# A change to a kernel

A Trainium2 kernel in Tile. Each change is traced through the code before it is run; then its result is given, and at the end why.

## The inputs

From the reference program:

~~~python
D_MODEL = 1024
BATCH = 1
SEQ = 256
DEPTH = 2
CTX_LEN = 256
GRID_W = 64
HEAD_DIM = 64
ROPE_BASE = 10000.0
EPS = 1e-6
BLOCK = 128
DIFF_HEADS = D_MODEL // (2 * HEAD_DIM)
DIFF_V_DIM = 2 * HEAD_DIM
HY_WIDTH = D_MODEL
HY_BANDS = 16
HY_EMB_DIM = 1 + 2 * HY_BANDS
HY_FF = 64
HY_FAST_DECAY = 0.3
HY_SLOW_DECAY = 1.5
HY_TARGET = 1e-2
SHORT_CONV = 3
SWA_Q_HEADS = D_MODEL // HEAD_DIM
SWA_KV_HEADS = 4
SWA_GROUP = SWA_Q_HEADS // SWA_KV_HEADS
WINDOW = 128
N_BRANCH = 3
N_EXPERTS = 16
D_EXPERT = 1024
CAPACITY_FACTOR = 2
IN_WIDTHS = (DIFF_HEADS * 2 * HEAD_DIM, DIFF_HEADS * 2 * HEAD_DIM, DIFF_HEADS * DIFF_V_DIM,
             3 * HY_WIDTH, SWA_Q_HEADS * HEAD_DIM, SWA_KV_HEADS * HEAD_DIM, SWA_KV_HEADS * HEAD_DIM,
             N_BRANCH * D_MODEL)
D_IN = sum(IN_WIDTHS)
kernel_name = "hybrid_diffattn_hyena_swa_ecmoe_dit"
_drawn_inputs = setup_inputs
def setup_inputs(seed: int = 0) -> dict:
    key = jax.random.key(seed)
    ks = jax.random.split(key, 28)
    D, L = D_MODEL, DEPTH
    def nrm(k, shape, s):
        return jax.random.normal(k, shape, jnp.float32) * s
    return {
        'x': nrm(ks[0], (BATCH, SEQ, D), 1.0),
        'c': nrm(ks[1], (BATCH, D), 1.0),
        'ctx': nrm(ks[2], (BATCH, CTX_LEN, D), 1.0),
        'c_ctx': nrm(ks[3], (D,), 1.0),
        'w_mod': nrm(ks[4], (L, D, 6 * D), 0.5 * D ** -0.5),
        'b_mod': nrm(ks[5], (L, 6 * D), 0.02),
        'norm1_g': 1.0 + nrm(ks[6], (L, D), 0.02),
        'norm2_g': 1.0 + nrm(ks[7], (L, D), 0.02),
        'w_in': nrm(ks[8], (L, D, D_IN), D ** -0.5),
        'diff_lambda': nrm(ks[9], (L, 4, HEAD_DIM), 0.1),
        'diff_subln_g': 1.0 + nrm(ks[10], (L, DIFF_V_DIM), 0.02),
        'hy_conv_w': nrm(ks[11], (L, SHORT_CONV, 3 * HY_WIDTH), SHORT_CONV ** -0.5),
        'hy_conv_b': nrm(ks[12], (L, 3 * HY_WIDTH), 0.02),
        'hy_ff_w1': nrm(ks[13], (L, HY_EMB_DIM, HY_FF), HY_EMB_DIM ** -0.5),
        'hy_ff_b1': nrm(ks[14], (L, HY_FF), 0.02),
        'hy_ff_w2': nrm(ks[15], (L, HY_FF, HY_FF), HY_FF ** -0.5),
        'hy_ff_b2': nrm(ks[16], (L, HY_FF), 0.02),
        'hy_ff_w3': nrm(ks[17], (L, HY_FF, 2 * HY_WIDTH), HY_FF ** -0.5),
        'hy_sin_freq': 1.0 + nrm(ks[18], (L, HY_FF), 0.02),
        'hy_bias': nrm(ks[19], (L, HY_WIDTH), 1.0),
        'swa_sink': nrm(ks[20], (L, SWA_Q_HEADS), 0.5),
        'w_branch': nrm(ks[21], (L, N_BRANCH, D, D), D ** -0.5),
        'w_out': nrm(ks[22], (L, D, D), D ** -0.5),
        'router_w': nrm(ks[23], (L, D, N_EXPERTS), D ** -0.5),
        'moe_w1': nrm(ks[24], (L, N_EXPERTS, D, D_EXPERT), D ** -0.5),
        'moe_w3': nrm(ks[25], (L, N_EXPERTS, D, D_EXPERT), D ** -0.5),
        'moe_w2': nrm(ks[26], (L, N_EXPERTS, D_EXPERT, D), D_EXPERT ** -0.5),
        'final_g': 1.0 + nrm(ks[27], (D,), 0.02),
    }
def setup_inputs(seed=0):
    import zlib
    import numpy as np
    out = dict(_drawn_inputs(seed))
    spreads = {}
    factors = {'norm1_g': 4.652,
     'norm2_g': 6.616,
     'diff_lambda': 6.986,
     'diff_subln_g': 64.0,
     'hy_conv_b': 4.914,
     'hy_ff_b1': 8.0,
     'hy_ff_b2': 8.0,
     'hy_sin_freq': 8.0,
     'swa_sink': 8.0,
     'final_g': 9.661}
    for name, (base, spread) in spreads.items():
        noise = np.random.default_rng([zlib.crc32(name.encode()), seed]).standard_normal(out[name].shape)
        drawn = base * np.exp(spread * noise) if base else spread * noise
        out[name] = __import__('jax').numpy.asarray(drawn.astype(out[name].dtype))
    for name, factor in factors.items():
        out[name] = (out[name] * factor).astype(out[name].dtype)
    return out
~~~

## The kernel

This version passes the check below. Parts that the changes do not touch are left out, as marked.

~~~python
import math
from collections import deque
from contextlib import ExitStack
import numpy as np
import concourse.bass as bass
import concourse.tile as tile
from concourse import mybir
from concourse._compat import with_exitstack
F32 = mybir.dt.float32
F32R = mybir.dt.float32r
BF = mybir.dt.bfloat16
I32 = mybir.dt.int32
AF = mybir.ActivationFunctionType
OP = mybir.AluOpType
AX = mybir.AxisListType
D = 1024
KT = 8
T = 256
L = 2
NE = 16
# ... lines 21 to 32 left out
def constants():
    f = np.float32
    ident = np.eye(128, dtype=f)
    tok = np.arange(T)
    row = (tok // GRID_W).astype(f)
# ... lines 38 to 54 left out
    fc, fs = np.cos(t[:, None] * w[None, :]), np.sin(t[:, None] * w[None, :])
# ... lines 56 to 61 left out
    emb = np.concatenate([tl.astype(np.float64), np.cos(a), -np.sin(a)], axis=-1).T.astype(f)
    dl = np.abs(np.linspace(math.log(1e-2) / 0.3, math.log(1e-2) / 1.5, D, dtype=f))
    dec = np.exp((-tl * dl).astype(np.float64)).astype(f)
# ... lines 65 to 72 left out
    def alloc(self, task=None):
# ... lines 74 to 81 left out
        self.arena, self.task, self.slab, self.i = arena, task, slab, i
# ... lines 83 to 101 left out
class Background:
    def __init__(self, width=4, rate=0.8):
        self.wait, self.live = deque(), deque()
        self.width, self.rate = width, rate
        self.credit = 0.0
        self.now = 0.0
        self.arena = Arena()
    def add(self, group, gen, need=0):
        self.wait.append(Task(group, gen, need))
# ... lines 111 to 118 left out
    def step(self, t):
        t0 = self.now
# ... lines 121 to 131 left out
    def pump(self, ns):
        self.credit = min(self.credit + ns * self.rate, 3000.0)
        self.start()
        if self.credit > 0:
            for t in self.live:
                if t.ready <= self.now:
                    self.step(t)
                    break
# ... lines 140 to 143 left out
    def drain(self, group):
        while any(t.group == group for t in (*self.live, *self.wait)):
            self.force()
# ... lines 147 to 149 left out
class Kernel:
    def __init__(self, ctx, tc, A, out, dbg=None, layers=L, stop=None):
        self.tc, self.nc, self.A, self.out, self.dbg = tc, tc.nc, A, out, dbg or {}
        self.layers, self.stop = layers, stop
        self.cnt = 0
        self.one = ctx.enter_context(tc.tile_pool(name="one", bufs=1))
# ... lines 156 to 159 left out
        self.bg = Background()
        self.Y, self.K = {}, {}
        self.flip = 0
    def sb(self, tag, shape, dt=F32, name="w"):
        self.cnt += 1
        return self.pool.tile(shape, dt, name=f"{name}_{self.cnt}", tag=tag, bufs=BUFS[tag])
    def keep(self, shape, dt=F32, name="k"):
        self.cnt += 1
        return self.one.tile(shape, dt, name=f"{name}_{self.cnt}")
    def bank(self, shape, tag="b"):
        self.cnt += 1
        return self.ps.tile(shape, F32, name=f"p_{self.cnt}", tag=tag, bufs={"b": 5, "d": 2, "m": 1}[tag])
    def tiny(self, n, dt=F32):
        return self.sb("t", [128, n], dt, "t")
    def mm(self, out, lhsT, rhs, start, stop, tiles=1):
        n = int(np.prod(out.shape[1:]))
        self.bg.now += max(56.0, n * (1.67 if lhsT.dtype == F32 else 0.42)) / tiles
        self.nc.tensor.matmul(out, lhsT=lhsT, rhs=rhs, start=start, stop=stop, skip_group_check=tiles > 1)
    def mm3(self, out, a, b, start, stop):
# ... lines 179 to 181 left out
        self.mm(out, al, bh, False, stop)
    def tr(self, out, in_):
        n = in_.shape[0]
        self.bg.now += 119.0
        self.nc.tensor.transpose(out, in_, self.ident[:n, :n])
    def acopy(self, out, in_, scale=1.0):
        self.nc.scalar.activation(out, in_, AF.Copy, scale=scale)
    def vcopy(self, out, in_):
        self.nc.vector.tensor_copy(out, in_)
    def copy(self, out, in_):
        self.flip ^= 1
        (self.acopy if self.flip else self.vcopy)(out, in_)
    def tt(self, out, a, b, op, eng=None):
        (eng or self.nc.vector).tensor_tensor(out=out, in0=a, in1=b, op=op)
    def stt(self, out, in0, scalar, in1, op0, op1):
        self.nc.vector.scalar_tensor_tensor(out=out, in0=in0, scalar=scalar, in1=in1, op0=op0, op1=op1)
# ... lines 198 to 203 left out
    def split(self, hi, lo, src, eng=None):
        self.acopy(hi, src)
        self.tt(lo, src, hi.bitcast(F32), OP.subtract, eng)
# ... lines 207 to 209 left out
    def rsqrt(self, out, ssum, n, inv):
# ... lines 211 to 220 left out
        for i in range(4):
# ... lines 222 to 225 left out
            self.stt(o, a, 1.5, y, OP.add, OP.mult)
            y = o
    def setup(self):
        nc, A = self.nc, self.A
        self.cst = self.keep([128, 672], name="cst")
        nc.scalar.dma_start(self.cst, A["cst"])
        self.ident = self.cst[:, 0:128]
# ... lines 233 to 235 left out
        cc = self.sb("a2", [16, 128], name="cc")
        nc.scalar.dma_start(cc[0:8], A["c"].rearrange("b (k p) -> (b k) p", p=128))
        nc.scalar.dma_start(cc[8:16], A["c_ctx"].rearrange("(k p) -> k p", p=128))
        xt = self.sb("a16", [128, 4, D], name="xtok")
        for i in range(2):
            nc.sync.dma_start(xt[:, i, :], A["x"][0, i * 128:(i + 1) * 128, :])
        for i in range(2):
            nc.sync.dma_start(xt[:, 2 + i, :], A["ctx"][0, i * 128:(i + 1) * 128, :])
        self.modc = [self.keep([128, 6, KT, 2], name=f"mod{l}") for l in range(L)]
        self.mod_raw = {}
        for i in range(4):
            t = self.sb("a16", [128, 2, 2 * D], name="wm0")
            nc.sync.dma_start(t, A["w_mod"][0].rearrange("(k p) n -> p k n", p=128)[:, 2 * i:2 * i + 2, 0:2 * D])
            for k in range(2):
                for v in range(2):
                    self.mod_raw[0, v, 2 * i + k] = t[:, k, v * D:(v + 1) * D]
        rows = []
        for l in range(L):
            ra = self.sb("a2", [128, 128], name="ra")
            rb = self.sb("a2", [128, 128], name="rb")
            r = 0
            for src in (A["b_mod"][l], A["norm1_g"][l], A["norm2_g"][l], A["hy_bias"][l], A["hy_conv_b"][l],
                        A["diff_subln_g"][l], A["final_g"]):
# ... lines 259 to 262 left out
            nc.scalar.dma_start(rb[0:72], A["hy_conv_w"][l].rearrange("j (k p) -> (j k) p", p=128))
            rows.append((ra, rb, r))
        lamr = self.sb("a2", [128, 512], name="lamr")
        nc.scalar.dma_start(lamr, A["diff_lambda"].rearrange("l a d -> (l a d)").partition_broadcast(128))
        self.sink = self.keep([128, 32], name="sink")
        self.nsink = self.keep([128, 32], name="nsink")
        nc.scalar.dma_start(self.sink, A["swa_sink"].rearrange("l h -> (l h)").partition_broadcast(128))
        hyr = self.sb("a1", [6, 64], name="hyr")
        for l in range(L):
            for j, n in enumerate(("hy_sin_freq", "hy_ff_b1", "hy_ff_b2")):
                nc.scalar.dma_start(hyr[l * 3 + j:l * 3 + j + 1], A[n][l:l + 1])
        self.wr = self.keep([128, L, KT, NE], name="wr")
        for l in range(L):
            nc.scalar.dma_start(self.wr[:, l], A["router_w"][l].rearrange("(k p) e -> p k e", p=128))
        st2 = self.sb("a4", [128, 640], name="st2")
        nc.scalar.dma_start(st2, A["cst2"])
        self.ones = self.keep([128, 128], name="ones")
        nc.vector.memset(self.ones, 1.0)
# ... lines 281 to 283 left out
        self.tr(p, cc)
        cT, th = self.tiny(16), self.tiny(16)
        self.vcopy(cT, p)
        nc.scalar.activation(th, cT, AF.Tanh, scale=0.5)
        self.stt(cT, th, 1.0, cT, OP.add, OP.mult)
# ... lines 289 to 292 left out
        xT = self.sb("a16", [128, KT, 512], name="xT")
        pss = self.bank([128, 4], "m")
        for k in range(KT):
            p = self.bank([128, 512])
            for i in range(4):
                self.tr(p[:, i * 128:(i + 1) * 128], xt[:, i, k * 128:(k + 1) * 128])
            self.copy(xT[:, k, :], p)
            self.sq_add(pss, xT[:, k, :], k, 4)
        self.xT = xT
        rinv = self.tiny(4)
        self.rsqrt(rinv, pss, 4, 1.0 / D)
        rb = self.bcast_rows(rinv, 4)
        self.spill = self.dram.tile([128, KT, 512], F32, name="spill")
        nc.gpsimd.dma_start(self.spill, xT)
        self.ts(self.nsink, self.sink, -1.0, None, OP.mult)
        self.tri = self.keep([128, 128], BF, name="tri")
        self.vcopy(self.tri, st2[:, 0:128])
        self.mask = self.keep([128, 2, 256], BF, name="mask")
        self.vcopy(self.mask.rearrange("p a b -> p (a b)"), st2[:, 128:640])
        self.identb = self.keep([128, 128], BF, name="identb")
        self.vcopy(self.identb, self.ident)
        self.prm = []
        for l in range(L):
            ra, rb_, r = rows[l]
            p = self.bank([128, 256])
            self.tr(p[:, 0:r], ra[0:r])
            self.tr(p[:, 128:200], rb_[0:72])
            q = self.keep([128, 200], name="prm")
            self.vcopy(q[:, 0:r], p[:, 0:r])
            self.vcopy(q[:, 128:200], p[:, 128:200])
# ... lines 323 to 326 left out
        self.tr(p[0:64, 0:6], hyr)
        self.hyc = self.keep([64, 6], name="hyc")
        self.vcopy(self.hyc, p[0:64, 0:6])
        lv = lamr.rearrange("p (l a d) -> p l a d", l=L, a=4)
        pr = self.sb("a2", [128, L, 2, 64], name="pr")
        self.tt(pr, lv[:, :, 0:4:2, :], lv[:, :, 1:4:2, :], OP.mult)
        sm = self.tiny(4)
        nc.vector.reduce_sum(sm.rearrange("p (l a) -> p l a", l=L), pr, axis=AX.X)
        ex = self.tiny(4)
        nc.scalar.activation(ex, sm, AF.Exp)
        self.nlam = self.keep([128, L], name="nlam")
        self.gsub = self.keep([128, L], name="gsub")
        for l in range(L):
            li = 0.8 - 0.6 * math.exp(-0.3 * l)
            self.stt(self.nlam[:, l:l + 1], ex[:, 2 * l + 1:2 * l + 2], -li, ex[:, 2 * l:2 * l + 1], OP.add, OP.subtract)
            self.ts(self.gsub[:, l:l + 1], self.prm[l]["subg"], 1.0 - li, None, OP.mult)
# ... lines 343 to 349 stand in the diff
    def sq_add(self, pss, x, k, nt):
        sq = self.sb("a2", [128, nt * 128], name="sq")
        self.nc.scalar.activation(sq, x, AF.Square)
        for i in range(nt):
            self.mm(pss[:, i:i + 1], sq[:, i * 128:(i + 1) * 128], self.ones[:, 0:1], k == 0 and i == 0, k == KT - 1 and i == nt - 1)
    def bcast_rows(self, r, nt):
        p = self.bank([128, nt * 128])
        for i in range(nt):
            dg = self.sb("a1", [128, 128], name="dg")
            self.ts(dg, self.ident, r[:, i:i + 1], None, OP.mult)
            self.mm(p[:, i * 128:(i + 1) * 128], self.ones, dg, True, True)
        rb = self.sb("a2", [128, nt * 128], name="rb")
        self.vcopy(rb, p)
        return rb
    def mod_load(self, l, v, k):
# ... lines 365 to 381 stand in the diff
            yield 2000.0
        p = self.bank([128, 2, 4, 32])
        for i in range(2):
            self.tr(p[:, i].rearrange("p c j -> p (c j)"), m[:, i * 128:(i + 1) * 128])
        o = self.modc[l][:, v].rearrange("p (c i) s -> p c i s", i=2)
        b = self.prm[l]["bmod"][:, v * 8:(v + 1) * 8].rearrange("p (c i) -> p c i", i=2)
        for i in range(2):
            self.tt(o[:, :, i, :], p[:, i, :, 0:2], b[:, :, i, None].to_broadcast([128, 4, 2]), OP.add)
        yield 0.0
    def mod_G(self, l, v):
        g = self.prm[l]["n1" if v == 1 else "n2"]
# ... lines 393 to 400 stand in the diff
                self.router_prep(0)
            if (l, v) == (1, 4):
                self.router_prep(1)
    def router_prep(self, l):
        if l == 0:
            self.gw, self.cr = {}, {}
        ns = 2 if l < L - 1 else 1
        gw = self.keep([128, ns, KT, NE], name="gw")
        cr = self.keep([128, ns, NE], name="cr")
        p = self.bank([128, ns, NE])
        for s in range(ns):
            self.tt(gw[:, s], self.wr[:, l], self.modc[l][:, 4, :, s:s + 1].to_broadcast([128, KT, NE]), OP.mult)
            for k in range(KT):
                sh = self.sb("a1", [128, 128], name="shb")
                self.ts(sh, self.ones, self.modc[l][:, 3, k, s:s + 1], None, OP.mult)
                self.mm(p[:, s], sh, self.wr[:, l, k, :], k == 0, k == KT - 1)
        self.vcopy(cr, p)
        self.gw[l], self.cr[l] = gw, cr
    def dft_consts(self):
        t = self.sb("a16", [128, 2, 4, 2, 256], F32R, name="dfth")
        for j in range(2):
            raw = self.sb("a4", [128, 2, 2, 256], name="dftr")
# ... lines 423 to 432 stand in the diff
        c1 = 6.28125
        c2 = float((np.array(2 * math.pi - c1, np.float32).view(np.uint32) & np.uint32(0xFFFFF000)).view(np.float32))
        c3 = 2 * math.pi - c1 - c2
# ... lines 436 to 470 stand in the diff
                    p = self.bank([128, W])
                    self.mm(p, z[:, tt * 128:(tt + 1) * 128], w3[:, d, :], True, True)
                    self.tt(h[d][:, tt, :], p, dec[:, tt, :], OP.mult)
# ... lines 474 to 485 stand in the diff
                hs = part(4 + j)
                if j == 0:
                    nc.vector.memset(h[1][0:1, 0, :], 0.0)
                self.tt(hs, h[0], h[1], op)
                hh = self.sb("a2", [128, 2, W], F32R, name="hh")
                hl = self.sb("a2", [128, 2, W], F32R, name="hl")
                self.split(hh, hl, hs)
                yield 3000.0
                dh, dl = self.dft[j]
                for ft in range(2):
                    p = self.bank([128, W])
                    for tt in range(2):
                        sl = slice(ft * 128, (ft + 1) * 128)
                        self.mm3(p, (dh[:, tt, sl], dl[:, tt, sl]), (hh[:, tt], hl[:, tt]), tt == 0, tt == 1)
                    self.tt(K[:, j, ft, c0:c0 + W], p, rn, OP.mult)
                    yield 0.0
        self.K[l] = K
    def make_h(self, rb, l, nt=512):
        hi = self.sb("a16", [128, KT, nt], F32R, name="hhi")
        lo = self.sb("a16", [128, KT, nt], F32R, name="hlo")
        m = self.modc[l]
        for k in range(KT):
            x = self.sb("a2", [128, nt], name="hx")
            self.tt(x, self.xT[:, k, :], rb, OP.mult)
            for s in range(2):
                v = x[:, s * 256:(s + 1) * 256]
                self.nc.scalar.activation(v, v, AF.Identity, bias=m[:, 0, k, s:s + 1], scale=m[:, 1, k, s:s + 1])
            self.split(hi[:, k, :], lo[:, k, :], x, self.nc.gpsimd if k % 2 else None)
# ... lines 514 to 518 left out
    def split_block(self, b):
        b.wh = self.sb("a4", [128, KT, 128], F32R, name="wh")
        b.wl = self.sb("a4", [128, KT, 128], F32R, name="wl")
        self.split(b.wh, b.wl, b.raw, self.nc.gpsimd)
# ... lines 523 to 527 left out
    def run_blocks(self, bl, nl, ahead=2):
        ns = 0
        for j, b in enumerate(bl):
# ... lines 531 to 540 left out
            for k in range(KT):
                t0 = self.bg.now
                self.mm3(p, (b.wh[:, k], b.wl[:, k]), (hi[:, k, 0:b.n], lo[:, k, 0:b.n]), k == 0, k == KT - 1)
                if k < KT - 1:
                    self.bg.pump(self.bg.now - t0)
            b.evac(p)
            self.bg.pump(self.bg.now - t0)
    def rope(self, raw, n=256):
        v = raw[:, 0:n]
        sh = self.sb("a1", [128, n], name="sh")
# ... lines 551 to 554 left out
    def turn(self, w, task):
        n = w.n
        p = self.bank([128, n, 128])
        for i in range(n):
            self.tr(p[:, i], w.ap[:, i * 128:(i + 1) * 128])
        w.drop()
        o = self.bg.arena.alloc(task)
# ... lines 562 to 564 left out
    def diff_task(self, l, h, q, k, vr, nq):
        return lambda task: self.diff_gen(task, l, h, q, k, vr, nq)
    def diff_gen(self, task, l, h, q, k, vr, nq):
        nc = self.nc
        ar = self.bg.arena
        p = self.bank([128, 4, 128])
        for i in range(4):
            self.tr(p[:, i], vr.ap[:, i * 128:(i + 1) * 128])
        vr.drop()
        vs = ar.alloc(task)
        vt = vs.v(4, 128)
        self.vcopy(vt, p)
        yield 2500.0
        y = self.sb("a2", [128, nq, 128], name="yd")
        ss = self.tiny(4)
        def scores(t):
            k0, n = (0, 512) if t < 2 else (256, 256)
            P, sm, nm = [], self.tiny(2), self.tiny(2)
            for m in range(2):
                p = self.bank([128, n])
                r = slice(m * 64, m * 64 + 64)
                self.mm(p, q.ap[r, t * 128:(t + 1) * 128], k.ap[r, k0:k0 + n], True, True)
                nc.vector.reduce_max(nm[:, m:m + 1], p, axis=AX.X, negate=True)
                e = ar.alloc(task)
# ... lines 589 to 596 left out
            self.stt(a, b, c, a, OP.mult, OP.add)
# ... lines 598 to 600 left out
        def pv(t, w):
            n, wt = w.n, w.v(w.n, 128)
            p = self.bank([128, 128])
            for i in range(n):
                self.mm(p, wt[:, i], vt[:, 4 - n + i], i == 0, i == n - 1)
            w.drop()
            self.vcopy(y[:, t], p)
            jk = self.sb("a1", [128, 128], name="jk")
            nc.scalar.activation(jk, y[:, t], AF.Square, accum_out=ss[:, t:t + 1])
        w0 = scores(0)
        yield 2500.0
        w1 = scores(1)
        yield 2500.0
        w0 = self.turn(w0, task)
        yield 2500.0
        w1 = self.turn(w1, task)
        pv(0, w0)
        yield 2000.0
        if nq == 4:
            w0 = scores(2)
            pv(1, w1)
            yield 1000.0
            w1 = scores(3)
            yield 4000.0
            w0 = self.turn(w0, task)
            w1 = self.turn(w1, task)
            yield 2500.0
# ... lines 628 to 631 left out
        for z in (q, k, vs):
            z.drop()
        yield 2000.0
        r = self.tiny(4)
        self.rsqrt(r[:, :nq], ss[:, :nq], nq, 1.0 / 128)
        self.tt(y, y, r[:, :nq, None].to_broadcast([128, nq, 128]), OP.mult)
        yield 4000.0
        p = self.bank([128, nq * 128])
        for i in range(nq):
            self.tr(p[:, i * 128:(i + 1) * 128], y[:, i])
        self.acopy(self.Y[l, 0][:, h], p, scale=self.gsub[:, l:l + 1])
        yield 0.0
    def swa_task(self, l, g, m, q, k, t, last):
        return lambda task: self.swa_gen(task, l, g, m, q, k, t, last)
    def swa_gen(self, task, l, g, m, q, k, t, last):
# ... lines 647 to 649 left out
        W = []
# ... lines 651 to 701 left out
    def hyena_gen(self, task, l, c, u3, ns):
# ... lines 703 to 712 left out
        uh = self.sb("a2", [128, 2, ns * 128], F32R, name="uh")
        ul = self.sb("a2", [128, 2, ns * 128], F32R, name="ul")
        pf = p.rearrange("p a s c -> p a (s c)")
# ... lines 716 to 730 left out
        for (ja, jb, op) in ((0, 1, OP.subtract), (1, 0, OP.add)):
            sa, sb = ar.alloc(task), ar.alloc(task)
# ... lines 733 to 736 left out
            yh = self.sb("a2", [128, 2, ns, 128], F32R, name="yh")
            yl = self.sb("a2", [128, 2, ns, 128], F32R, name="yl")
            self.split(yh, yl, a)
# ... lines 740 to 742 left out
        yield 8000.0
# ... lines 744 to 752 left out
        self.stt(uv, uv, self.prm[l]["hyb"][:, c:c + 1], p, OP.mult, OP.add)
# ... lines 754 to 756 left out
        yield 0.0
    def mixer(self, l):
        nc, A = self.nc, self.A
        full = l < L - 1
        nq = 4 if full else 2
        nt = nq * 128
        ns = nq // 2
        bl = []
        win = A["w_in"][l]
# ... lines 766 to 768 left out
        def add(srcs, hl, n, evac, pre=None):
            bl.append(Block(srcs, hl, n, evac, pre))
        def cols(w, c0, n=128):
            return [((slice(0, 128), slice(0, KT), slice(0, n)), w.rearrange("(k p) n -> p k n", p=128)[:, :, c0:c0 + n])]
        def newY(b):
            def f():
                self.Y[l, b] = self.sb("a16", [128, KT, nt], name="Y")
            return f
        def ev_q(key, n, scale):
            def f(p):
                r = self.bg.slot()
                self.acopy(r.ap[:, 0:n], p, scale=scale)
# ... lines 781 to 783 left out
        def pre_hy():
            self.bg.drain("filter")
            newY(1)()
        def pre_diff():
            newY(0)()
            for _ in range(2):
                self.bg.arena.grow(self.sb("a16", [128, 8, 512], name="arena"))
        def hyena_in():
            for c in range(KT):
                for j in range(3):
                    def ev_c(p, c=c, j=j):
                        st["u", j] = self.conv(l, p, j * 8 + c, ns)
                        if j == 2:
                            self.bg.add("hy", self.hyena_task(l, c, [st.pop(("u", i)) for i in range(3)], ns), 4)
                    add(cols(win, O_HY + j * D + c * 128), H, nt, ev_c, pre_hy if c == 0 and j == 0 else None)
        def diff_in():
            for h in range(NH):
                def ev_v(p, h=h):
                    vr = self.bg.slot()
                    self.acopy(vr.ap, p)
                    self.bg.add("diff", self.diff_task(l, h, st.pop("q"), st.pop("k"), vr, nq), 4)
                add(cols(win, O_DQ + h * 128), H, nt, ev_q("q", nt, 0.125), pre_diff if h == 0 else None)
                add(cols(win, O_DK + h * 128), H, 512, ev_q("k", 512, 1.0))
                add(cols(win, O_DV + h * 128), H, 512, ev_v)
        def branch(b, first, group):
            def pre():
                self.bg.drain(group)
                if full:
                    self.yb = tuple(self.sb("a16", [128, KT, nt], F32R, name="yb") for _ in range(2))
                else:
                    t = self.sb("a16", [128, 2, KT, nt], F32R, name="yb")
                    self.yb = (t[:, 0], t[:, 1])
                y = self.Y.pop((l, b))
                for k in range(KT):
                    self.split(self.yb[0][:, k], self.yb[1][:, k], y[:, k], nc.gpsimd if k % 2 else None)
            for j in range(KT):
                def ev_g(p):
                    g = self.bg.slot()
                    nc.scalar.activation(g.ap[:, 0:nt], p, AF.Tanh, scale=0.5)
                    st["g"] = g
                def ev_b(p, j=j):
                    sl = st.pop("g")
                    g = sl.ap[:, 0:nt]
                    if first and j == 0:
                        self.merged = self.sb("a16", [128, KT, nt], name="merged")
                    o = self.merged[:, j]
                    if first:
                        self.stt(o, g, 1.0, p, OP.add, OP.mult)
                    else:
                        self.stt(g, g, 1.0, p, OP.add, OP.mult)
                        self.tt(o, o, g, OP.add, nc.gpsimd)
                    sl.drop()
                add(cols(win, O_GT + b * D + j * 128), H, nt, ev_g, pre if j == 0 else None)
                w = A["w_branch"][l, b]
                if b < 2:
                    srcs = cols(w, j * 128)
                else:
                    v = w.rearrange("(g hh m d) n -> g hh d m n", g=2, hh=2, m=4)
                    srcs = [((slice(hh * 64, hh * 64 + 64), slice(g * 4, g * 4 + 4), slice(0, 128)),
                             v[g, hh][:, :, j * 128:(j + 1) * 128]) for g in range(2) for hh in range(2)]
                add(srcs, lambda: self.yb, nt, ev_b)
        def swa_in():
            for j in range(2):
                def ev_sv(p, j=j):
                    if j == 0:
                        self.svt = [self.sb("a2", [128, 4, 128], name="svt") for _ in range(2)]
                    vr = self.bg.slot()
                    self.acopy(vr.ap, p)
                    q = self.bank([128, 4, 128])
                    for i in range(4):
                        self.tr(q[:, i], vr.ap[:, i * 128:(i + 1) * 128])
                    vr.drop()
                    self.vcopy(self.svt[j], q)
                add(cols(win, O_SV + j * 128), H, 512, ev_sv)
            for g in range(2):
                def ev_sk(p, g=g):
                    r = self.sb("a2", [128, 512], name="sk")
                    self.acopy(r, p)
# ... lines 862 to 864 left out
                for m in range(4):
                    def ev_s(p, g=g, m=m):
                        ev_q("sq", nt, 0.125)(p)
                        q = st.pop("sq")
                        for t in range(nq):
                            self.bg.add("swa", self.swa_task(l, g, m, q, st["sk", g], t, t == nq - 1), 2)
                    add([((slice(0, 128), slice(0, KT), slice(hh * 64, hh * 64 + 64)),
                          cols(win, O_SQ + (g * 8 + hh * 4 + m) * 64, 64)[0][1]) for hh in range(2)], H, nt, ev_s)
# ... lines 873 to 878 left out
        def pre_out():
            if full:
                self.xT = self.sb("a16", [128, KT, 512], name="xT")
                nc.gpsimd.dma_start(self.xT, self.spill)
                self.mg = tuple(self.sb("a16", [128, KT, nt], F32R, name="mg") for _ in range(2))
            else:
                t = self.sb("a16", [128, 2, KT, nt], F32R, name="mg")
                self.mg = (t[:, 0], t[:, 1])
            for k in range(KT):
                hi, lo, m = self.mg[0][:, k], self.mg[1][:, k], self.merged[:, k]
                self.acopy(hi, m, scale=0.5)
                self.stt(lo, m, 0.5, hi.bitcast(F32), OP.mult, OP.subtract)
            self.bg.drain("mod")
# ... lines 892 to 905 stand in the diff
        ns = nq // 2
        M = 32 * ns
        NC = 128 // M
        N = D // NC
        nf = N // 128
        mod = self.modc[l]
        chunks = []
        for e in range(NE):
            for n in ("moe_w1", "moe_w3", "moe_w2"):
                for hf in range(2):
                    chunks.append(A[n][l, e].rearrange("(k p) n -> p k n", p=128)[:, hf * 4:hf * 4 + 4, :])
        self.mw = []
        self.mused = 0
        def fill(room):
            while len(self.mw) < min(len(chunks), self.mused + room):
                t = self.sb("a16", [128, 4, D], name="mw")
# ... lines 922 to 937 stand in the diff
            mb = m3[:, :, :, None].to_broadcast([128, 2, ns, NE])
            self.tt(aff, aff, mb, OP.subtract)
            nc.scalar.activation(aff, aff, AF.Exp)
# ... lines 941 to 952 stand in the diff
                xr = [x2[:, 0], x2[:, 1]]
            todo = [(t, hf) for t in range(nq) for hf in range(2)]
            def xrow():
                t, hf = todo.pop(0)
                p = self.bank([128, 4, 128])
                for k in range(4):
# ... lines 959 to 972 stand in the diff
            for i in range(2):
                self.tr(p[:, i], mk[:, i * 128:(i + 1) * 128])
            mt = self.sb("a1", [128, 2, E2], name="mt")
            mb16 = self.sb("a1", [128, 2, E2], BF, name="mb")
            self.vcopy(mt, p)
            self.vcopy(mb16, p)
            p = self.bank([128, 2, E2])
            self.mm(p[:, 0], self.tri, mb16[:, 0], True, True)
            self.mm(p[:, 1], self.onesb, mb16[:, 0], True, False)
            self.mm(p[:, 1], self.tri, mb16[:, 1], False, True)
            self.stt(mt, p, 1.0, mt, OP.add, OP.mult)
            while todo:
                xrow()
            S = [self.sb("a4", [128, 2, 512], F32R, name="S") for _ in range(ns)]
            xg, sgt, yS = {}, {}, {}
            def select(g):
                for s in range(ns):
                    for i in range(2):
                        o = S[s][:, i, g * 128:(g + 1) * 128].rearrange("p (e c) -> p e c", e=4)
                        self.tt(o, self.iota1[:, None, :].to_broadcast([128, 4, CAP]),
                                mt[:, i, s * NE + g * 4:s * NE + g * 4 + 4, None].to_broadcast([128, 4, CAP]), OP.is_equal)
            def gather(g):
                xg[g] = [self.sb("a4", [128, 4, 4, M], name="xg") for _ in range(2)]
                for k2 in range(4):
                    p = self.bank([128, 2, ns, 128])
                    for kk in range(2):
                        k = k2 * 2 + kk
                        for s in range(ns):
                            for i in range(2):
                                for h in range(2):
                                    self.mm(p[:, kk, s], xr[h][:, s * 2 + i, k * 128:(k + 1) * 128],
                                            S[s][:, i, g * 128:(g + 1) * 128], i == 0 and h == 0, i == 1 and h == 1)
                    for kk in range(2):
                        k = k2 * 2 + kk
                        for s in range(ns):
                            o = xg[g][k // 4][:, k % 4, :, s * 32:s * 32 + 32]
                            v = p[:, kk, s].rearrange("p (e c) -> p e c", e=4)
                            if s == 0:
                                nc.scalar.activation(o, v, AF.Identity, bias=mod[:, 3, k, s:s + 1], scale=mod[:, 4, k, s:s + 1])
                            else:
                                self.ts(o, v, mod[:, 4, k, s:s + 1], mod[:, 3, k, s:s + 1], OP.mult, OP.add)
            def back(g):
                p = self.bank([128, nq, 128])
                for s in range(ns):
                    for i in range(2):
                        sg = self.sb("a1", [128, 4, CAP], name="sg")
                        self.tt(sg, S[s][:, i, g * 128:(g + 1) * 128].bitcast(F32).rearrange("p (e c) -> p e c", e=4),
                                aff[:, i, s, g * 4:g * 4 + 4, None].to_broadcast([128, 4, CAP]), OP.mult)
                        self.tr(p[:, s * 2 + i], sg.rearrange("p e c -> p (e c)"))
                sgt[g] = self.sb("a2", [128, nq, 128], name="sgt")
# ... lines 1023 to 1034 stand in the diff
                    yS[g] = [self.sb("a4", [128, D], name="yS") for _ in range(ns)]
                st = lambda k: xg[g][k // 4][:, k % 4, j, :]
                w = self.mw[6 * e:6 * e + 6]
                a = self.bank([128, N])
                prod(a, st, w[0:2])
                s1 = self.sb("a2", [128, N], name="s1")
                nc.scalar.activation(s1, a, AF.Silu)
                b = self.bank([128, N])
                w = self.mw[6 * e:6 * e + 6]
                prod(b, st, w[2:4])
                self.tt(s1, s1, b, OP.mult)
                p = self.bank([128, nf, 128])
                for f in range(nf):
                    self.tr(p[:, f], s1[:, f * 128:(f + 1) * 128])
                aT = self.sb("a2", [128, nf, 128], name="aT")
                self.vcopy(aT, p)
                y = self.bank([128, N], "d")
                w = self.mw[6 * e:6 * e + 6]
                prod(y, lambda k: aT[:, k % nf, (k // nf) * M:(k // nf + 1) * M], w[4:6])
                for c in range(NC):
                    for s in range(ns):
                        self.copy(yS[g][s][j * 32:(j + 1) * 32, c * N:(c + 1) * N], y[c * M + s * 32:c * M + s * 32 + 32, :])
            def scatter(g):
                for k in range(KT):
                    p = self.bank([128, ns, 256], "d")
                    for s in range(ns):
                        self.mm(p[:, s], yS[g][s][:, k * 128:(k + 1) * 128],
                                sgt[g][:, 2 * s:2 * s + 2].rearrange("p i t -> p (i t)"), True, True)
                        sl = slice(s * 256, s * 256 + 256)
# ... lines 1064 to 1070 stand in the diff
            for g in range(1, 4):
                select(g)
            for e in range(NE):
                if e == NE - 1:
                    self.pss = self.bank([128, 4], "m")
                expert(e)
                g, j = divmod(e, 4)
# ... lines 1078 to 1095 stand in the diff
        self.rsqrt(r, self.pss, 4, 1.0 / D)
        return self.bcast_rows(r, 4)
    def final(self):
        nc = self.nc
        r = self.tiny(2)
        self.rsqrt(r, self.pss[:, 0:2], 2, 1.0 / D)
        for k in range(KT):
            v = self.xT[:, k, 0:256]
            self.acopy(v, v, scale=self.prm[0]["fin"][:, k:k + 1])
        for t in range(2):
            for hf in range(2):
                p = self.bank([128, 512])
                for k in range(4):
                    self.tr(p[:, k * 128:(k + 1) * 128], self.xT[:, hf * 4 + k, t * 128:(t + 1) * 128])
                o = self.sb("a2", [128, 512], name="o")
                if hf:
                    self.acopy(o, p, scale=r[:, t:t + 1])
# ... lines 1113 to 1115 left out
    def run(self):
        self.mod_raw = {}
# ... lines 1118 to 1121 left out
        self.bg.add("mod", lambda task: self.mod_rest())
        for l in range(L):
            fill, body = self.moe(l)
            last = bl[-KT]
            ev = last.evac
            def first(p, ev=ev, fill=fill):
                ev(p)
                fill(4)
# ... lines 1130 to 1132 left out
            if l < L - 1:
# ... lines 1134 to 1139 left out
def backbone(ctx, tc, A, out):
    Kernel(ctx, tc, A, out).run()
_INS = ["x", "c", "ctx", "c_ctx", "w_mod", "b_mod", "norm1_g", "norm2_g", "w_in", "diff_lambda", "diff_subln_g",
        "hy_conv_w", "hy_conv_b", "hy_ff_w1", "hy_ff_b1", "hy_ff_w2", "hy_ff_b2", "hy_ff_w3", "hy_sin_freq",
        "hy_bias", "swa_sink", "w_branch", "w_out", "router_w", "moe_w1", "moe_w3", "moe_w2", "final_g"]
def kernel(**inputs):
    import concourse.bacc as bacc
    from concourse.bass_utils import run_bass_kernel_spmd
    nc = bacc.Bacc("TRN2", target_bir_lowering=False, num_devices=1)
    arrays, A = {}, {}
    for name, a in [(n, inputs[n]) for n in _INS] + list(constants().items()):
        a = np.ascontiguousarray(a)
        arrays[f"in_{name}_dram"] = a
        A[name] = nc.dram_tensor(f"in_{name}_dram", a.shape, mybir.dt.from_np(a.dtype), kind="ExternalInput").ap()
    out = nc.dram_tensor("out_0_dram", (1, T, D), F32, kind="ExternalOutput").ap()
    with tile.TileContext(nc) as tc:
        backbone(tc, A, out)
    r = run_bass_kernel_spmd(nc, [arrays], core_ids=[0])
    return r.results[0]["out_0_dram"]
~~~

## The check

Each version is built for the chip and then run in the instruction-level simulator with its race detector on. The run must end, and the outputs must be finite and agree with the reference within bounds. A version can fail by a data race, a semaphore race, a deadlock, NaN or inf, wrong values, a read of memory that it has not written, or a refusal by the build. The simulator fills memory that was never written with NaN and refuses most reads of bytes that still belong to an earlier tile. Tile gives a tile its slot at its first write; tiles of one tag take their slots in the order in which the code first writes them, while other ready work may be reordered; a deadlock over slots is found when the kernel is built.

## Change 1, to the kernel above

~~~diff
--- before.py
+++ after.py
@@ -343,7 +343,7 @@
         self.dft_consts()
         self.bg.add("filter", lambda task: self.filter(0))
         for v in range(2):
-            for _ in self.mod_vec(0, v, False):
+            for _ in self.mod_vec(0, v, None, False):
                 pass
         self.mod_G(0, 1)
         return rb
@@ -365,17 +365,19 @@
         t = self.sb("a4", [128, D], name="wm")
         self.nc.sync.dma_start(t, self.A["w_mod"][l, k * 128:(k + 1) * 128, v * D:(v + 1) * D])
         self.mod_raw[l, v, k] = t
-    def mod_vec(self, l, v, pause=True):
+    def mod_vec(self, l, v, nxt=None, pause=True):
         acc = self.bank([128, 256], "m")
         for k in range(KT):
-            if (l, v, k) not in self.mod_raw:
-                self.mod_load(l, v, k)
-                yield 4000.0
             w = self.mod_raw.pop((l, v, k))
             for c in range(4):
                 self.mm(acc[c * 32:(c + 1) * 32, :], self.sc[:, k, :], w[:, c * 256:(c + 1) * 256], k == 0, k == KT - 1, 4)
+            if k < KT - 1:
+                if (l, v, k + 1) not in self.mod_raw:
+                    self.mod_load(l, v, k + 1)
+            elif nxt:
+                self.mod_load(*nxt, 0)
             if pause:
-                yield 8000.0
+                yield 5000.0
         m = self.sb("a1", [128, 256], name="mrow")
         self.vcopy(m, acc)
         if pause:
@@ -393,8 +395,11 @@
         m = self.modc[l][:, v]
         self.stt(m, m, 1.0, g[:, :, None].to_broadcast([128, KT, 2]), OP.add, OP.mult)
     def mod_rest(self):
-        for l, v in ((0, 2), (0, 3), (0, 4), (0, 5), (1, 0), (1, 1), (1, 2), (1, 3), (1, 4), (1, 5)):
-            yield from self.mod_vec(l, v)
+        vs = [(0, 2), (0, 3), (0, 4), (0, 5), (1, 0), (1, 1), (1, 2), (1, 3), (1, 4), (1, 5)]
+        self.mod_load(0, 2, 0)
+        yield 3000.0
+        for i, (l, v) in enumerate(vs):
+            yield from self.mod_vec(l, v, vs[i + 1] if i < len(vs) - 1 else None)
             if v in (1, 4):
                 self.mod_G(l, v)
             if (l, v) == (0, 4):
@@ -423,10 +428,8 @@
             self.nc.scalar.dma_start(raw, self.A["dft"][:, 2 * j:2 * j + 2])
             self.split(t[:, 0, 2 * j:2 * j + 2], t[:, 1, 2 * j:2 * j + 2], raw)
         self.dft = [(t[:, 0, j], t[:, 1, j]) for j in range(4)]
-    def sin_layer(self, p, l, j):
+    def sin_layer(self, p, l, j, a, n, z):
         f, b = self.hyc[:, l * 3:l * 3 + 1], self.hyc[:, l * 3 + j:l * 3 + j + 1]
-        a = self.sb("a1", [64, 256], name="arg")
-        n = self.sb("a1", [64, 256], name="rn")
         self.ts(a, p, b, f, OP.add, OP.mult)
         self.ts(n, a, 1.0 / (2.0 * math.pi), MAGIC, OP.mult, OP.add)
         self.ts(n, n, MAGIC, None, OP.subtract)
@@ -436,35 +439,37 @@
         for c in (c1, c2, c3):
             self.stt(a, n, -c, a, OP.mult, OP.add)
         self.ts(a, a, PI_IN, -PI_IN, OP.min, OP.max)
-        z = self.sb("a1", [64, 256], name="z")
         self.nc.scalar.activation(z, a, AF.Sin)
-        return z
     def filter(self, l):
         nc, A = self.nc, self.A
-        emb = self.sb("a1", [33, 256], name="emb")
-        nc.scalar.dma_start(emb, A["emb"])
-        w12 = self.sb("a1", [64, 2, 64], name="w12")
-        nc.scalar.dma_start(w12[0:33, 0], A["hy_ff_w1"][l])
-        nc.scalar.dma_start(w12[:, 1], A["hy_ff_w2"][l])
+        fs = self.sb("a16", [128, 8, 512], name="fs")
+        hs_ = fs.rearrange("p a (b c) -> p (a b) c", b=2)
+        def part(i):
+            return fs[:, i, :].rearrange("p (a c) -> p a c", a=2)
+        emb = hs_[0:33, 10]
+        w12 = hs_[0:64, 15, 0:128].rearrange("p (a c) -> p a c", a=2)
+        arg, rnd, z = hs_[0:64, 12], hs_[0:64, 13], hs_[0:64, 14]
+        W = 256
+        w3, dec = part(0)[0:64], part(1)
+        def load(c0):
+            nc.sync.dma_start(w3, A["hy_ff_w3"][l].rearrange("f (d c) -> f d c", d=2)[:, :, c0:c0 + W])
+            nc.sync.dma_start(dec, A["dec"].rearrange("(a p) c -> p a c", p=128)[:, :, c0:c0 + W])
+        nc.sync.dma_start(emb, A["emb"])
+        nc.sync.dma_start(w12[0:33, 0], A["hy_ff_w1"][l])
+        nc.sync.dma_start(w12[:, 1], A["hy_ff_w2"][l])
+        load(0)
+        yield 3000.0
         p = self.bank([128, 256])
         self.mm(p[0:64], w12[0:33, 0], emb, True, True)
-        z = self.sin_layer(p[0:64], l, 1)
+        self.sin_layer(p[0:64], l, 1, arg, rnd, z)
         yield 7000.0
         p = self.bank([128, 256])
         self.mm(p[0:64], w12[:, 1], z, True, True)
-        z = self.sin_layer(p[0:64], l, 2)
+        self.sin_layer(p[0:64], l, 2, arg, rnd, z)
         yield 7000.0
         K = self.sb("a16", [128, 2, 2, D], name="K")
-        W = 256
-        fs = self.sb("a16", [128, 8, 512], name="fs")
-        def part(i):
-            return fs[:, i, :].rearrange("p (a c) -> p a c", a=2)
         for hf in range(D // W):
             c0 = hf * W
-            w3 = part(0)[0:64]
-            nc.scalar.dma_start(w3, A["hy_ff_w3"][l].rearrange("f (d c) -> f d c", d=2)[:, :, c0:c0 + W])
-            dec = part(1)
-            nc.scalar.dma_start(dec, A["dec"].rearrange("(a p) c -> p a c", p=128)[:, :, c0:c0 + W])
             h = [part(2), part(3)]
             for tt in range(2):
                 for d in range(2):
@@ -474,12 +479,14 @@
                 yield 3000.0
             pn = self.bank([128, W])
             for i, (d, tt) in enumerate(((0, 0), (0, 1), (1, 0), (1, 1))):
-                ab = self.sb("a1", [128, W], name="ab")
+                ab = hs_[:, 12 if i % 2 else 15]
                 nc.scalar.activation(ab, h[d][:, tt, :], AF.Abs)
                 self.mm(pn, self.ones, ab, i == 0, i == 3)
                 if i % 2:
                     yield 2000.0
-            rn = self.sb("a1", [128, W], name="rn")
+            rn = hs_[:, 13]
+            if c0 + W < D:
+                load(c0 + W)
             self.ts(rn, pn, EPS, None, OP.add)
             nc.vector.reciprocal(rn, rn)
             for j, op in enumerate((OP.add, OP.subtract)):
@@ -892,14 +899,27 @@
             assert not self.bg.live and not self.bg.wait
             self.bg.arena = Arena()
             self.pss = self.bank([128, 4], "m")
+            self.plg = self.bank([128, 256])
         for j in range(KT):
             def ev_o(p, j=j):
                 for s in range(ns):
                     sl = slice(s * 256, s * 256 + 256)
                     self.stt(self.xT[:, j, sl], p[:, sl], self.modc[l][:, 2, j, s:s + 1], self.xT[:, j, sl], OP.mult, OP.add)
-                self.sq_add(self.pss, self.xT[:, j, 0:nt], j, nq)
+                self.bg.add("post", lambda task, j=j: self.post(l, j, ns))
             add(cols(A["w_out"][l], j * 128), lambda: self.mg, nt, ev_o, pre_out if j == 0 else None)
         return bl
+    def post(self, l, k, ns):
+        sq = self.sb("a2", [128, ns * 256], name="sq")
+        self.nc.scalar.activation(sq, self.xT[:, k, 0:ns * 256], AF.Square)
+        yield 2500.0
+        for s in range(ns):
+            self.mm(self.plg[32 * s:32 * s + NE], self.gw[l][:, s, k], self.xT[:, k, s * 256:(s + 1) * 256],
+                    k == 0, k == KT - 1, ns + 1)
+        n = 2 * ns
+        for i in range(n):
+            self.mm(self.pss[:, i:i + 1], sq[:, i * 128:(i + 1) * 128], self.ones[:, 0:1], k == 0 and i == 0,
+                    k == KT - 1 and i == n - 1)
+        yield 0.0
     def moe(self, l):
         nc, A = self.nc, self.A
         nq = 4 if l < L - 1 else 2
@@ -922,16 +942,21 @@
                 nc.sync.dma_start(t, chunks[len(self.mw)])
                 self.mw.append(t)
         def body():
+            self.bg.drain("post")
             xT = self.xT
             r = self.tiny(nq)
             self.rsqrt(r, self.pss[:, 0:nq], nq, 1.0 / D)
-            p = self.bank([128, nq, NE])
-            for t in range(nq):
-                for k in range(KT):
-                    self.mm(p[:, t], xT[:, k, t * 128:(t + 1) * 128], self.gw[l][:, t // 2, k], k == 0, k == KT - 1)
+            lg = self.sb("a1", [128, 256], name="lg")
+            for s in range(ns):
+                self.vcopy(lg[32 * s:32 * s + NE], self.plg[32 * s:32 * s + NE])
+            pl = [self.bank([128, 2, NE]) for _ in range(ns)]
+            for s in range(ns):
+                for i in range(2):
+                    z = slice(32 * s, 32 * s + NE)
+                    nc.tensor.transpose(pl[s][:, i], lg[z, i * 128:(i + 1) * 128], self.ident[z, z])
             aff = self.sb("a1", [128, 2, ns, NE], name="aff")
             for t in range(nq):
-                self.stt(aff[:, t % 2, t // 2], p[:, t], r[:, t:t + 1], self.cr[l][:, t // 2], OP.mult, OP.add)
+                self.stt(aff[:, t % 2, t // 2], pl[t // 2][:, t % 2], r[:, t:t + 1], self.cr[l][:, t // 2], OP.mult, OP.add)
             mx = self.tiny(nq)
             m3 = mx.rearrange("p (i s) -> p i s", i=2)
             nc.vector.reduce_max(m3, aff, axis=AX.X)
@@ -941,12 +966,6 @@
             nc.vector.reduce_sum(m3, aff, axis=AX.X)
             nc.vector.reciprocal(mx, mx)
             self.tt(aff, aff, mb, OP.mult)
-            E2 = ns * NE
-            p = self.bank([128, 256])
-            for i in range(2):
-                self.tr(p[0:E2, i * 128:(i + 1) * 128], aff[:, i].rearrange("p s e -> p (s e)"))
-            wk = self.sb("a1", [E2, 256], name="wk")
-            self.vcopy(wk, p[0:E2])
             xr = [self.sb("a16", [128, nq, D], F32R, name="xr") for _ in range(2)] if l < L - 1 else None
             if xr is None:
                 x2 = self.sb("a16", [128, 2, nq, D], F32R, name="xr")
@@ -959,14 +978,25 @@
                     self.tr(p[:, k], xT[:, hf * 4 + k, t * 128:(t + 1) * 128])
                 pf = p.rearrange("p a b -> p (a b)")
                 o = slice(hf * 512, hf * 512 + 512)
-                self.acopy(xr[0][:, t, o], pf, scale=r[:, t:t + 1])
-                self.stt(xr[1][:, t, o], pf, r[:, t:t + 1], xr[0][:, t, o].bitcast(F32), OP.mult, OP.subtract)
+                f = self.sb("a2", [128, 512], name="xf")
+                self.acopy(f, pf, scale=r[:, t:t + 1])
+                self.split(xr[0][:, t, o], xr[1][:, t, o], f, nc.gpsimd)
+            xrow()
+            xrow()
+            E2 = ns * NE
+            p = self.bank([128, 256])
+            for i in range(2):
+                self.tr(p[0:E2, i * 128:(i + 1) * 128], aff[:, i].rearrange("p s e -> p (s e)"))
+            wk = self.sb("a1", [E2, 256], name="wk")
+            self.vcopy(wk, p[0:E2])
             for _ in range(4):
                 m8 = self.tiny(8)
                 nc.vector.max(m8[0:E2], wk)
                 w2 = self.sb("a1", [E2, 256], name="wk")
                 nc.vector.match_replace(w2, m8[0:E2], wk, -1.0)
                 wk = w2
+            for _ in range(min(4, len(todo))):
+                xrow()
             mk = self.sb("a1", [E2, 256], name="mk")
             self.ts(mk, wk, 0.0, None, OP.is_lt)
             p = self.bank([128, 2, E2])
@@ -1023,12 +1053,14 @@
                 self.vcopy(sgt[g], p)
             def prod(out, st, ws):
                 for k in range(KT):
+                    t0 = self.bg.now
                     w = ws[k // 4]
                     for c in range(NC):
                         self.mm(out[c * M:(c + 1) * M, :], st(k), w[:, k % 4, c * N:(c + 1) * N], k == 0, k == KT - 1, NC)
                     if k % 4 == 3:
                         self.mused += 1
                         fill(room)
+                    self.bg.pump((self.bg.now - t0) * 0.25)
             def expert(e):
                 g, j = divmod(e, 4)
                 if j == 0:
@@ -1064,7 +1096,8 @@
                         self.stt(xT[:, k, sl], p[:, s], mod[:, 5, k, s:s + 1], xT[:, k, sl], OP.mult, OP.add)
                     if g == 3:
                         self.sq_add(self.pss, xT[:, k, 0:nq * 128], k, nq)
-            room = 5
+            room = 6
+            fill(room)
             select(0)
             gather(0)
             back(0)
@@ -1078,18 +1111,16 @@
                 if j == 2 and g < 3:
                     gather(g + 1)
                     back(g + 1)
-                    if g == 2:
-                        if l < L - 1:
-                            self.dft_consts()
-                            self.bg.add("filter", lambda task: self.filter(l + 1))
-                        else:
-                            room = 7
                 if j == 3:
                     scatter(g)
-                for _ in range(3):
-                    self.bg.pump(2000.0)
-                if e == NE - 2:
+                if l < L - 1 and e == 1:
+                    room = 3
+                if l < L - 1 and e == 3:
+                    self.dft_consts()
+                    self.bg.add("filter", lambda task: self.filter(l + 1))
+                if e == NE - 3:
                     self.bg.drain("filter")
+                    room = 5
         return fill, body
     def norm_next(self, l, nl):
         r = self.tiny(4)
~~~

### Trace

**1. Hunks in order.**
- H1: setup calls `mod_vec(0, v, None, False)`.
- H2: `mod_vec` pops without loading first and prefetches `k + 1` or `nxt` (tag a4); bank "m".
- H3: `mod_rest` preloads (0,2,0) and passes `nxt`.
- H4: `sin_layer` takes `a, n, z` from the caller.
- H5: `filter` puts emb, w12, arg, rnd, z, w3, dec into one a16 tile `fs`; DMAs move to sync; `fs` is now written before `K`.
- H6: `ab` and `rn` become views of `fs`; `load(c0 + W)` prefetch.
- H7: `pre_out` adds `self.plg` (tag "b"); `ev_o` defers to `post`, which writes `plg` and `pss`.
- H8: `body` drains "post", copies `plg` to `lg`, transposes into `pl[s]`.
- H9, H10: `aff` transpose moves after two `xrow()`; `xrow` goes through `xf` (a2) and `split` on GpSimd.
- H11: `prod` pumps the background.
- H12, H13: `room` becomes 6, 3, 5; filter starts at e == 3, drains at e == 13.

**2. H1 to H3: does every pop find its key?** Setup fills (0, 0..1, 0..7). `mod_rest` loads (0,2,0); at k = 0 the pop succeeds and (0,2,1) is loaded; at k = 7 `mod_load(*nxt, 0)` loads (0,3,0). For (1,5), `nxt` is None. `run` has `self.mod_raw = {}` before lines left out; setup assigns it again and consumes it there. All keys exist, with at most two `wm` tiles live.

**3. H5, H6: layout of `fs`.** `hs_[j]` is 256 columns; `part(i)` = `hs_[2i], hs_[2i+1]`. So w3 = 0,1; dec = 2,3; h = 4..7; `part(4)` = 8,9; `part(5)` = 10,11; arg 12; rnd 13; z 14; w12 15.
- emb (10) is read only by the first matmul; `part(5)` is written later at j = 1.
- w12 (15) is last read by the second matmul; `ab` at i = 0 overwrites it afterwards.
- `ab` uses 15, 12, 15, 12; `rn` uses 13; both after the second `sin_layer`.
- z (14) is read as `w12[:, 1], z`, then rewritten by `activation(z, a, AF.Sin)`, which follows the matmul through `p` and `a`. It then survives all four hf trips, since nothing else writes 14.
- `load(c0 + W)` comes after the trip's reads of `w3` and `dec`; at hf = 3, 768 + 256 < 1024 is false, so no access beyond D.
Each region is written before it is read, and one tile carries the dependencies.

**4. H7: `plg` groups.** For l = 0, ns = 2: outputs are partitions 0..15 and 32..47, 256 fp32 columns, one bank. The Trainium skill, PSUM — Partial Sum Buffer, states that a first matmul clears bits per bank and per quadrant written, and that groups in different quadrants are independent. s = 0 is quadrant 0 and s = 1 is quadrant 1, so `k == 0` on both is sound. Both use all 128 rows, so only the column tile differs. `pss` starts once at `k == 0 and i == 0`, in its own bank "m".

**5. Does k = 0 issue first?** Tasks are queued j = 0..7. `pump` steps the first ready task in `live`; task 0 yields 2500 earlier than task 1, so it is ready no later. The bodies of `step`, `start` and `force` are left out. On the printed lines the order is k = 0 first. `gw[l]` is written in `router_prep` within "mod", and `pre_out` has `self.bg.drain("mod")` before any `ev_o`. For l = 1, `gw` has ns = 1 and s runs to 0 only.

**6. Bank count.** Tag "b" has 5 slots. `plg` holds one from post 0 until the `lg` copy. Out-projection blocks each take one of tag "d" instead and free it in `ev_o`, so `plg` alone leaves 4 to rotate. In `body`, `plg` is freed by the copies before `pl[0]`, `pl[1]` are needed for long. No cycle there.

**7. H8: transposes.** `lg[0:16]` and `lg[32:48]` are written by `vcopy` and only those rows are read. For s = 1: input `lg[32:48, 0:128]`, identity `ident[32:48, 32:48]`, both starting at partition 32, output 128 by 16. The Trainium skill, TensorE: Matmul & The Clock Gate, requires the row position to match the operands' start at 0/32/64/96; 32 qualifies. s = 0 and s = 1 are different row tiles, which must not write one bank together; `pl = [self.bank(...) for _ in range(ns)]` gives each its own. Index: `pl[t // 2][:, t % 2]` for t = 3 is s = 1, i = 1, tokens 384..511, matching the old `t * 128`.

**8. H9, H10: `xrow` counts and operands.** l = 0: 8 items, taken 2 + 4 + 2. l = 1: 4 items, taken 2 + min(4, 2) + 0. `xrow` has its own local `p`. GpSimd's subtract reads `f` and `hi`, both SBUF, the same form as `split_block`. `E2` and `wk` are defined before their use at `nc.vector.max`.

**9. H11: can a pumped step share a resource with an open group?** During l = 0 experts the live tasks are "mod" remains and "filter". "mod" was drained in `pre_out`, so bank "m" has no second claimant. Filter holds `pn` ("b") from i = 0 across yields; after the last yield it is read by `self.ts(rn, pn, ...)`. Meanwhile expert code holds `a`, then `b`, then `p`, each freed by readers written in the same expert; `gather` frees each bank in its trip. With `pn` pinned, four slots rotate. A pumped filter `p` lands in another bank than the open `prod` group, so its start flag clears nothing of that group.

**10. H12, H13: a16 slots.** `fill` keeps `len(self.mw)` at `mused + room`. Does `w = self.mw[6e:6e+6]` hold the needed chunks at room 3? At the start of expert e, mused = 6e, length 6e+3, so `w[0:2]` exists; then mused = 6e+2, length 6e+5 covers `w[2:4]`; then 6e+4, length 6e+7 covers `w[4:6]`. The slice is retaken each time. At `k % 4 == 3` the finished chunk has already been read in program order. Live a16 tiles for l = 0: xT, two xr (until `gather(3)` at e = 10), plus mw. Early: 3 + 6 = 9. From e = 3: 3 + 3 mw + dfth + fs + K = 9. After e = 13: xT + K + 5 mw = 7, plus dfth if still read. The old peak was xT + 5 mw + dfth + fs + K = 9 after xr died. `BUFS` is left out; the peaks agree at 9. For l = 1: xT + x2 + 6 = 8. In setup, `fs` now precedes `K`, with the same total once both live; `fs` is live two yields longer, beside hhi, hlo and dfth after `wm0` tiles are consumed.

**11. Short tags.** `sq` (a2) is held over one yield, at most four live by `width=4`; `xf` is freed within `xrow`; `lg` is freed after the transposes. The filter uses fewer a1 tiles than before. The a2 count is in `BUFS`, left out.

**12. Weighing.** No printed line gives a certain fault. The riskiest new access is the partition-32 transpose, closed by the separate `pl[s]` banks, followed by the `plg` accumulation, closed by distinct quadrants. The remaining risk is a slot deadlock on a16 or a2, with counts equal to the earlier peak. The forecast is a pass.

Verdict before the run: it passes the check (chance of passing: 64 in 100).

### Result

The version passed the check.

## Why change 1 passed

A near version failed with a data race:

~~~text
PsumBankConflict: PSUM bank conflict (core 0): PE WRITE(p_1677_8812) and the earlier PE WRITE(p_1677_8812) both use PSUM bank 0, partitions 0-31, and nothing orders them: the earlier instruction is PE instruction #4757 and engine PE is only synchronized with PE instructions through #4756. PSUM collision: two Tensor Engine matmuls from different row tiles (stationary operands at SBUF partitions 0 and 32, tiling mode 32x128) write the same PSUM bank quadrant (partitions 0-127 and 0-127) without ordering. The PE array runs different row tiles of one tiling mode concurrently; on trn2 this is NRT error 1004 (PSUM_COLLISION) at 4 or more fp32 columns per matmul and silently wrong sums at 1-2 colum [cut]
~~~

From that version to this one:

~~~diff
--- before.py
+++ after.py
@@ -950,12 +950,12 @@
             for s in range(ns):
                 self.vcopy(lg[32 * s:32 * s + NE], self.plg[32 * s:32 * s + NE])
-            p = self.bank([128, 2, ns, NE])
-            for i in range(2):
-                for s in range(ns):
+            pl = [self.bank([128, 2, NE]) for _ in range(ns)]
+            for s in range(ns):
+                for i in range(2):
                     z = slice(32 * s, 32 * s + NE)
-                    nc.tensor.transpose(p[:, i, s], lg[z, i * 128:(i + 1) * 128], self.ident[z, z])
+                    nc.tensor.transpose(pl[s][:, i], lg[z, i * 128:(i + 1) * 128], self.ident[z, z])
             aff = self.sb("a1", [128, 2, ns, NE], name="aff")
             for t in range(nq):
-                self.stt(aff[:, t % 2, t // 2], p[:, t % 2, t // 2], r[:, t:t + 1], self.cr[l][:, t // 2], OP.mult, OP.add)
+                self.stt(aff[:, t % 2, t // 2], pl[t // 2][:, t % 2], r[:, t:t + 1], self.cr[l][:, t // 2], OP.mult, OP.add)
             mx = self.tiny(nq)
             m3 = mx.rearrange("p (i s) -> p i s", i=2)
~~~

The most fragile new access is the router transpose `nc.tensor.transpose(pl[s][:, i], lg[z, i * 128:(i + 1) * 128], self.ident[z, z])`. With `z = slice(32 * s, 32 * s + NE)`, s = 0 takes operands from partitions 0..15 and s = 1 from partitions 32..47, so the two are different row tiles, and both write 128 output partitions. The rule comes from the Trainium skill, PSUM — Partial Sum Buffer, and the message agrees with it: two TensorE writes from different row tiles of one tiling mode must not reach one bank quadrant unordered, and queue order does not separate them. `pl = [self.bank([128, 2, NE]) for _ in range(ns)]` gives each row tile its own PSUM tile and so its own bank; the two transposes that share `pl[s]` use the same row tile.

The near version had `p = self.bank([128, 2, ns, NE])`, 64 fp32 columns in one bank, with s as the inner loop, so consecutive transposes alternated row tiles. Its message names two PE writes to `p_1677_8812`, the earlier of them instruction #4757, with stationary operands at partitions 0 and 32: likely `p[:, 0, 0]` and `p[:, 0, 1]`. At 16 columns each, the message puts that at error 1004 on trn2 (not run). The simulator pass settles nothing about the chip.

The trace in hindsight. Step 7 decided it: it saw the two row tiles and the separate `pl[s]` banks. Step 10 is false in "`fs` is live two yields longer": `fs` is now written before the new `yield 3000.0` and both `yield 7000.0`, so three. Steps 1 and 10 also present `fs` before `K` as new, but the old code already wrote `fs` first, by the `w3` DMA, and `K` only at `self.tt(K[:, j, ft, c0:c0 + W], p, rn, OP.mult)`; only the order of the `self.sb` calls changed. Step 9 is false in listing "mod" remains among the live tasks: `pre_out` has `self.bg.drain("mod")` and then asserts that no task is live or waiting. Step 5 rested on the left-out `step`, `start` and `force`; steps 10 and 11 rested on the left-out `BUFS`, and step 10's old peak of 9 was an inferred limit. Step 2 leaned on left-out lines of `run`. The result settles the slot-deadlock doubt for a16 and a2 and shows that the `post` order gave values within bounds.

To carry over. When a change adds matmuls or PE transposes of one tiling mode whose operands start at different 32-partition offsets and which can reach one bank quadrant, check that each row tile writes its own PSUM tile, or that a wait or an explicit drain orders them, since disjoint columns of one bank quadrant and PE program order do not keep them apart.
